# A change to a kernel

A Trainium2 kernel in Tile. Each change is traced through the code before it is run; then its result is given, and at the end why.

## The inputs

From the reference program:

~~~python
D_MODEL = 1024
BATCH = 1
SEQ = 512
DEPTH = 2
GRID_W = 64
CTX_LEN = 256
GDN_HEADS = 4
GDN_DK = 128
GDN_DV = 128
GDN_QK = GDN_HEADS * GDN_DK
GDN_V = GDN_HEADS * GDN_DV
GDN_CHUNK = 64
GDN_SHORT_CONV = 5
POOL_WINDOWS = (2, 4, 8, 16)
N_POOL = len(POOL_WINDOWS)
POOL_DIM = D_MODEL // 2
POOL_GROUP = POOL_DIM // N_POOL
E_K = GDN_QK
E_V = 2 * GDN_QK
E_GATE = E_V + GDN_V
E_POOL = E_GATE + GDN_V
E_SCAL = E_POOL + POOL_DIM
EVEN_IN = E_SCAL + 4 * GDN_HEADS
EVEN_MIX = GDN_V + POOL_DIM
SC_DIM = D_MODEL // 2
SC_WIDTH = 3
CF_DIM = D_MODEL // 2
CF_WIDTH = 31
ODD_IN = 3 * SC_DIM + 2 * CF_DIM
ODD_MIX = SC_DIM + CF_DIM
D_FF = ((8 * D_MODEL // 3 + 127) // 128) * 128
FFN_CONV = 3
ALPHA = (2 * DEPTH) ** 0.25
BETA = (8 * DEPTH) ** -0.25
LN_EPS = 1e-5
RMS_EPS = 1e-6
kernel_name = 'hybrid_gdn_pool_conv_diffusion_block'
_first_inputs = setup_inputs
_narrow_inputs = setup_inputs
~~~

The reference program's inputs, by name, type and shape:

~~~text
x: float32 [1, 512, 1024]
c: float32 [1, 1024]
ctx: float32 [1, 256, 1024]
c_ctx: float32 [1024]
ada_w: float32 [2, 1024, 6144]
ada_b: float32 [2, 6144]
ln_g: float32 [2, 2, 1024]
ln_b: float32 [2, 2, 1024]
even_w_in: float32 [1024, 2576]
even_w_out: float32 [1024, 1024]
gdn_conv_w: float32 [5, 1536]
gdn_a_log: float32 [2, 4]
gdn_dt_bias: float32 [2, 4]
gdn_norm_w: float32 [128]
pool_w: float32 [4, 128, 128]
pool_scale: float32 [512]
odd_w_in: float32 [1024, 2560]
odd_w_out: float32 [1024, 1024]
sconv_w: float32 [3, 512]
conf_conv_w: float32 [31, 512]
conf_ln_g: float32 [512]
conf_ln_b: float32 [512]
ffn_w_up: float32 [2, 1024, 5632]
ffn_conv_w: float32 [2, 3, 3, 2816]
ffn_w_down: float32 [2, 2816, 1024]
~~~

## The kernel

This version passes the check below. Parts that the changes do not touch are left out, as marked.

~~~python
import math
from contextlib import ExitStack
import concourse.bass as bass
import concourse.tile as tile
from concourse import mybir
from concourse._compat import with_exitstack
F32 = mybir.dt.float32
F32R = mybir.dt.float32r
AF = mybir.ActivationFunctionType
ALU = mybir.AluOpType
AX = mybir.AxisListType
P = 128
T = 512
C = 256
D = 1024
KD = D // P
H = 4
DFF = 2816
KF = DFF // P
NCH = 6
NCC = 2
ALPHA = 4.0 ** 0.25
LN_EPS = 1e-5
RMS_EPS = 1e-6
GW = 64
GR = T // GW
HALVES = ((0, 256), (256, 512))
WHOLE = ((0, 512),)
# ... lines 29 to 42 stand in the diff
SHARE_OUT = (0.35, 0.5)
SHARE_ODD = 0.1
SHARE_ADA = 0
# ... lines 46 to 52 stand in the diff
AHEAD = 3
ADA_FFN = 4
ADA0 = 2
ADA_RATE = 2
AHEAD_ODD = 4
BANKS = (4, 4)
EVEN_RINGS = ("0", "1")
# ... lines 60 to 67 stand in the diff
W1 = 1
W2 = 1
PD = 1
ADN = 3
REST_DVE = 0
LN_POOL = ()
LN_POOL_OUT = (3,)
LN_DVE = ()
OUT_ORDER = (0, 3, 1, 5, 6, 2, 7, 4)
FAR = 6
ODD = 'c0 c1 s0 c2 s1 c3 s2 s3'
PK, RAWS, SPLITS = 4, 4, 4
WK = [0, 1]
EARLY = 1
KT = 1
PIN_ADA = 0
BIG = ("p0", "p1", "late", "tmp")
BUFS = dict(p0=4, p1=4, late=4, tmp=5, kc=4, vc=2, vt=5, el=4, ec=2, mg=8, inv=10, z=3, at=2, n1=2, vn=2, kd=4, s0=2, s1=2,
            oo=8, osq=1, ada=4)
# ... lines 87 to 93 left out
def together(chains, n, each=None):
    active = []
    while chains or active:
        while chains and len(active) < n:
            active.append(chains.pop(0))
        for x in list(active):
            if next(x, 0) == 0:
                active.remove(x)
        if each:
            each()
class Kernel:
# ... lines 105 to 109 left out
    def pool(self, name, bufs=1, psum=False, ctx=None):
        kw = {"space": bass.MemoryType.PSUM} if psum else {}
        return (ctx or self.ctx).enter_context(self.tc.tile_pool(name=name, bufs=bufs, **kw))
    def constants(self):
        nc, a = self.nc, self.a
        cp = self.cp = self.pool("const")
        self.cvec = cp.tile([P, KD, 2], F32, name="cvec")
        nc.sync.dma_start(out=self.cvec, in_=a["cvec"])
        prm = cp.tile([P, a["prm"].shape[1]], F32, name="prm")
        nc.sync.dma_start(out=prm, in_=a["prm"])
        for name, (o, shape) in PARAMS.items():
            n = math.prod(shape)
            v = prm[:, o:o + n]
            if len(shape) == 2:
                v = v.rearrange("p (a b) -> p a b", b=shape[1])
            if len(shape) == 3:
                v = v.rearrange("p (a b c) -> p a b c", b=shape[1], c=shape[2])
            setattr(self, name, v)
        self.ones = cp.tile([P, P], F32, name="ones")
        nc.vector.memset(self.ones, 1.0)
        self.onesn = cp.tile([P, 2], F32, name="onesn")
        nc.vector.memset(self.onesn, 1.0 / D)
        self.eps = cp.tile([P, 2], F32, name="eps")
# ... lines 133 to 141 stand in the diff
        self.nc.sync.dma_start(out=raw[:, :n], in_=src)
        return raw[:, :n]
    def piece(self, raw, ring=None, pin=False):
        nc = self.nc
        n = raw.shape[-1]
        tile_ = ring or (lambda nm: self.wp.tile([P, PK * P], F32R, tag=nm, bufs=SPLITS, name=nm))
        hi, lo = tile_("w_hi"), tile_("w_lo")
        r = nc.scalar.copy(out=hi[:, :n], in_=raw)
        if pin:
            self.tc.keep_in_program_order(r)
        self.nl += self.share
        eng = nc.vector if self.nl >= 1 else nc.gpsimd
        self.nl %= 1
        r = eng.tensor_tensor(out=lo[:, :n], in0=raw, in1=hi[:, :n].bitcast(F32), op=SUB)
        if pin:
            self.tc.keep_in_program_order(r)
# ... lines 158 to 161 left out
    def weights(self, src, ring=None):
        return [w for raw in self.raws(src) for w in self.piece(raw, ring)]
    def products(self, srcs, ring, first):
        srcs = list(srcs)
        ps = []
        ws, self.ready = self.ready, []
        n = max(len(ws), 1)
        del srcs[:len(ws)]
        ws += [self.weights(srcs.pop(0), ring if i >= n else None) for i in range(len(ws), first)]
        for c0, c1 in HALVES:
            for i, w in enumerate(ws):
                if c0 == 0:
                    ps.append(self.mm("half_ps"))
                self.gemm(ps[i][:, c0:c1], w, self.uh, self.ul, c0, c1)
        def take():
            if ps:
                return ps.pop(0)
            p = self.mm("prod_ps")
# ... lines 180 to 182 left out
    def gemm(self, o, ws, xh, xl, c0, c1, tick=None, ks=None, pin=False, clear=True):
        nc = self.nc
        n = len(xh) if ks else len(ws)
        for k in ks or range(n):
            if tick and k % PK == 0:
                tick()
            wh, wl = ws[k]
            for i, (w, x) in enumerate(((wh, xh), (wh, xl), (wl, xh))):
                r = nc.tensor.matmul(out=o, lhsT=w, rhs=x[k][:, c0:c1], start=clear and k == i == 0,
                                     stop=k == n - 1 and i == 2, skip_group_check=pin)
                if pin:
                    self.tc.keep_in_program_order(r)
# ... lines 195 to 197 left out
        return self.ps.tile([P, T], F32, tag=f"bank{r}", bufs=BANKS[int(r)], name=name)
    def mm(self, name="mm"):
        return self.bank(self.rings[0], name)
    def gd(self, name="gd"):
        return self.bank(self.rings[1], name)
    def start(self, km):
        nc, a = self.nc, self.a
        tags = [t for t in ("p0", "p1", "late", "ec", "el", "mg", "vt") for _ in range(self.bufs[t])]
        htags = [t for t in ("kc", "vc", "n1", "at", "s0", "s1", "kd", "vn", "oo") for _ in range(self.bufs[t])]
        half = lambda i, dt, nm: self.ep.tile([P, C], dt, tag=htags[i], bufs=self.bufs[htags[i]], name=nm)
        aw, xi, ci, wk = [], [], [], {}
        for g in range(4):
            for k in range(KD):
                t = tags.pop(0) if g < 3 or k < 4 else "ada"
                w = (self.ada_tile(0) if t == "ada" else self.big("ada_w", t)[:, 0:T] if t in BIG else
                     self.t2(t, "ada_w").rearrange("p a b -> p (a b)"))
                nc.sync.dma_start(out=w, in_=a["ada0"][g, :, k])
                aw.append(w)
            for k in (2 * g, 2 * g + 1):
                xi.append([self.ep.tile([P, C], F32, tag="inv", bufs=self.bufs["inv"], name="x_in") for _ in HALVES])
                for x, (c0, c1) in zip(xi[k], HALVES):
                    nc.sync.dma_start(out=x, in_=a["xT"][:, k, c0:c1])
                ci.append(half(k, F32, "c_in"))
                nc.sync.dma_start(out=ci[k], in_=a["ctxT"][:, k])
            if g in WK:
                i = WK.index(g) * PK * P
                wk[g] = [self.raw(a["even_in"][4 + m][:, i:i + PK * P]) for m in range(2)]
        nc.sync.dma_start(out=km, in_=a["even_k"])
        self.ch = [half(8 + k, F32R, "ch") for k in range(KD)]
# ... lines 227 to 232 stand in the diff
        nc.scalar.dma_start(out=raw[:, :, 0:16], in_=a["w_scal"])
        self.split(raw[:, :, 0:16], wsc[:, :, 0:16], wsc[:, :, 16:32])
        m0 = self.cp.tile([P, 16, 2], F32, name="m0")
        ws = [[], []]
        pc = self.gd("qkv_ps")
        pre = [(self.mm("qkv_ps"), pc[:, C * m:C * m + C]) for m in range(2)]
        psc = [self.gd("scal_ps")[0:32, 0:n] for n in (T, C)]
        def keys(k):
            for m in range(2):
                self.gemm(pre[m][0], ws[m], self.ah, self.al, 0, T, ks=(k,), pin=True)
                self.gemm(pre[m][1], ws[m], self.ch, self.cl, 0, C, ks=(k,), pin=True, clear=m == 0)
        def ada(g, ps, ks):
            for k in ks:
                q = 32 * (k % 4)
                r = nc.tensor.matmul(out=ps[q:q + 2, :], lhsT=cs[:, k, :], rhs=aw[8 * g + k],
                                     start=k < 4, stop=k >= 4, skip_group_check=True)
                if PIN_ADA:
                    self.tc.keep_in_program_order(r)
        for g in range(4):
            ps = self.mm("ada_ps")
            nc.vector.memset(ps, 0.0)
            ada(g, ps, range(4))
# ... lines 255 to 258 left out
            ada(g, ps, range(4, 8))
            rows = self.big("ada_rows")[:, 0:T]
            nc.scalar.copy(out=rows, in_=ps)
# ... lines 262 to 265 left out
            pt = self.gd("ada_t")
            for j in range(4):
                r = nc.tensor.matmul(out=pt[:, 2 * j:2 * j + 2], lhsT=rows[:, j * P:(j + 1) * P], rhs=self.sel2,
                                     start=True, stop=True)
                if PIN_ADA:
                    self.tc.keep_in_program_order(r)
            ptv = pt[:, 0:8].rearrange("p (s n w) -> p s n w", s=2, n=2)
            for s in range(2):
                dst = m0[:, 8 * s + 2 * g:8 * s + 2 * g + 2, :]
                b = self.mb0[:, 8 * s + 2 * g:8 * s + 2 * g + 2]
                nc.vector.scalar_tensor_tensor(out=dst, in0=ptv[:, s], scalar=float(s), in1=b.broadcast_to([P, 2, 2]),
                                               op0=ADD, op1=ADD)
            for k in (2 * g, 2 * g + 1):
                parts = [(x, 0, self.ah[k][:, c0:c1], self.al[k][:, c0:c1]) for x, (c0, c1) in zip(xi[k], HALVES)]
                for i, (x, w, h, l) in enumerate([*parts, (ci[k], 1, self.ch[k], self.cl[k])]):
                    nc.vector.tensor_scalar(out=x, in0=x, scalar1=m0[:, 8 + k, w:w + 1], scalar2=m0[:, k, w:w + 1],
                                            op0=MUL, op1=ADD)
                    self.split(x, h, l, nc.vector if i else None)
            if g in wk:
                for m in range(2):
                    ws[m] += self.piece(wk[g][m], pin=True)
        self.scalars(psc, wsc, 3)
        keys(6)
        keys(7)
        return pre, psc
    def scalars(self, ps, w, g):
        for k in (2 * g, 2 * g + 1):
            for o, xh, xl in zip(ps, (self.ah, self.ch), (self.al, self.cl)):
                for i, x in enumerate((xh, xl)):
                    r = self.nc.tensor.matmul(out=o, lhsT=w[:, k, 0:32], rhs=x[k], start=k == i == 0,
                                              stop=k == KD - 1 and i == 1)
# ... lines 297 to 316 stand in the diff
        self.nc.vector.tensor_tensor(out=t, in0=t, in1=self.mbias[:, i0:i0 + n], op=ADD)
        return t
    def modulation(self, j, sh, sc, tag):
        nc = self.nc
        cols = self.cp.tile([P, 4, KD], F32, name=f"cols_{tag}")
        g, b = self.lng[:, j], self.lnb[:, j]
        nc.vector.scalar_tensor_tensor(out=cols[:, 0], in0=sc, scalar=1.0, in1=g, op0=ADD, op1=MUL)
        nc.vector.scalar_tensor_tensor(out=cols[:, 1], in0=sc, scalar=1.0, in1=b, op0=ADD, op1=MUL)
        nc.vector.tensor_tensor(out=cols[:, 1], in0=cols[:, 1], in1=sh, op=ADD)
        nc.vector.tensor_scalar(out=cols[:, 2], in0=g, scalar1=ALPHA, scalar2=None, op0=MUL)
        nc.vector.tensor_scalar(out=cols[:, 3], in0=b, scalar1=ALPHA, scalar2=None, op0=MUL)
        return cols
    def ln_partial(self, z, st, c0, c1, first, eng=None):
        nc = self.nc
        if not st:
# ... lines 332 to 343 left out
    def ln_stats(self, st, rest, c0, c1, ones, res):
# ... lines 345 to 347 left out
        pe = self.gd("ln_e")
        def sums(x, y, last):
            for e, t in enumerate((x, y)):
                for i in range(n):
                    nc.tensor.matmul(out=pe[:, 2 * (n * e + i):2 * (n * e + i) + 2], lhsT=t[:, i * P:(i + 1) * P],
                                     rhs=ones, start=e == 0 and i == 0 and not last, stop=last,
                                     skip_group_check=True)
        def wide(x):
            d = self.tp.tile([P, 4, P], F32, tag="lnd", bufs=2, name="ln_d")
            nc.vector.tensor_tensor(out=d[:, 0:n], in0=self.ident[:, None, :].broadcast_to([P, n, P]),
                                    in1=x.broadcast_to([P, n, P]), op=MUL)
            o = self.gd("ln_w")[:, 0:w]
            nc.tensor.matmul(out=o, lhsT=self.ones, rhs=d[:, 0:n].rearrange("p a b -> p (a b)"), start=True, stop=True)
            res.append(o)
# ... lines 362 to 384 left out
    def split(self, x, h, l, eng=None):
        nc = self.nc
        nc.scalar.copy(out=h, in_=x)
        (eng or nc.gpsimd).tensor_tensor(out=l, in0=x, in1=h.bitcast(F32), op=SUB)
    def ln_apply(self, zs, st, rest, half, cols, uh, ul):
# ... lines 390 to 394 left out
        for i, (x, op) in enumerate(zip(list(res), (SUB, MUL))):
            y = x
            if far:
                y = self.tp.tile([P, C], F32, tag="lnw", bufs=2, name="ln_sb")
                nc.scalar.copy(out=y, in_=x)
            for n, k in enumerate(OUT_ORDER if uh is None else range(KD)):
# ... lines 401 to 414 left out
                else:
                    u = self.tp.tile([P, C], F32, tag="u", bufs=3, name="ln_u")
                    nc.scalar.activation(out=u, in_=z, func=AF.Identity, scale=self.cols[cols][:, 0, k:k + 1],
                                         bias=self.cols[cols][:, 1, k:k + 1])
# ... lines 419 to 423 left out
    def residual(self, cols):
        for k in range(KD):
            self.nc.scalar.activation(out=self.zs[k], in_=self.zs[k], func=AF.Identity, scale=cols[:, 2, k:k + 1],
                                      bias=cols[:, 3, k:k + 1])
            yield 1
    def out_proj(self, src, nk, xh, xl, gt, cols, uh, ul, ahead=0, between=None, ring=None, first=()):
        nc, zs = self.nc, self.zs
        odd = cols == 2
        for _ in self.late:
            pass
        self.share = SHARE_OUT[odd] if nk == KD else SHARE
        last = LAST[odd] if nk == KD else LAST_FFN
# ... lines 436 to 438 left out
        def tile_(m, ws, c0, c1, tick=None, ps=None):
            if ps is None:
                ps = self.mm("out_ps")[:, c0:c1]
                self.gemm(ps, ws, xh, xl, c0, c1, tick=tick)
            nc.vector.scalar_tensor_tensor(out=zs[m][:, c0:c1], in0=ps, scalar=gt[:, m:m + 1], in1=zs[m][:, c0:c1],
                                           op0=MUL, op1=ADD)
        part = [self.mm("out_ps") for _ in range(ahead)]
        for i in (0, 1):
            for m in range(ahead):
                w = self.piece(self.raw(src[m][:, i * PK * P:(i + 1) * PK * P]))
                self.gemm(part[m], [None] * (i * PK) + w, xh, xl, 0, T, ks=range(i * PK, (i + 1) * PK))
        for m in range(KD - last):
            if m < ahead:
# ... lines 452 to 455 left out
            if between:
                between(m)
        norm = []
        if nk != KD:
            self.share = SHARE_DOWN
        tick = lambda: norm and next(norm[0], 0)
        ms = list(range(KD - last, KD))
        keep = {}
        for half in HALVES:
            for m in ms:
                ws = keep.pop(m, None) or (self.weights(src[m], ring) if ring else load(m))
                tile_(m, ws, *half, tick)
                if m != ms[-1]:
                    self.ln_partial(zs[m], st, *half, False, nc.vector if nk == KD and PD else None)
                if half == HALVES[0] and (ring or m == ms[-1] and nk * P <= PK * SPLITS * P):
                    keep[m] = ws
                if between:
                    between(m)
            norm.append(self.ln_apply(zs, st, zs[ms[-1]], half, cols, uh, ul))
            ms.reverse()
            if half == HALVES[0]:
                self.ready = [self.weights(x) for x in first]
        together(norm, 1)
        self.share = SHARE
        if cols is not None:
            self.late = self.residual(self.cols[cols])
    def ffn(self, layer, gt, cols):
        nc = self.nc
        with ExitStack() as ctx:
            fp = self.pool(f"ffn{layer}", ctx=ctx)
            ring = lambda nm: fp.tile([P, T], F32R, tag="h", bufs=2 * (KF - KD), name=nm)
            temp = lambda i, nm: fp.tile([P, T], F32, tag=("acc", "hid")[i], bufs=2, name=nm)
            self.ada_tile = lambda k: fp.tile([P, T], F32, tag="ada", bufs=ADA_FFN, name="ada_w")
            hh, hl = list(self.ah), list(self.al)
            up = self.a["ffn_up"]
            if layer == 0:
# ... lines 492 to 499 stand in the diff
                pa, pg = take(), take()
                if m >= KD:
                    hh.append(ring("hh"))
                    hl.append(ring("hl"))
                w = self.fconv[:, layer, m]
                acc = temp(0, "f_acc")
                nc.scalar.activation(out=acc, in_=pa, func=AF.Copy, scale=w[:, 4:5])
                av = acc.rearrange("p (r c) -> p r c", c=GW)
                sv = pa.rearrange("p (r c) -> p r c", c=GW)
                for dr in (-1, 0, 1):
                    for dc in (-1, 0, 1):
                        if dr == 0 and dc == 0:
                            continue
                        tap = 3 * (dr + 1) + dc + 1
                        r0, r1 = max(0, -dr), GR - max(0, dr)
                        q0, q1 = max(0, -dc), GW - max(0, dc)
                        o = av[:, r0:r1, q0:q1]
                        nc.vector.scalar_tensor_tensor(out=o, in0=sv[:, r0 + dr:r1 + dr, q0 + dc:q1 + dc],
                                                       scalar=w[:, tap:tap + 1], in1=o, op0=MUL, op1=ADD)
                nc.scalar.activation(out=acc, in_=acc, func=AF.Silu)
# ... lines 520 to 523 left out
                if layer == 0 and m >= ADA0:
                    self.ada_rest(int(ADA_RATE * (m + 1)) - int(ADA_RATE * m), True)
                if layer == 0 and m == KF - 1:
                    self.columns(1)
            def between(m):
                if layer == 0 and self.ada_next < 80:
                    self.ada_rest(min(ADN, 80 - self.ada_next), True)
                    if self.ada_next == 80:
                        self.columns(2)
            u = (None, None) if cols is None else (self.uh, self.ul)
            self.out_proj(self.a["ffn_down"][layer], KF, hh, hl, gt(), cols, *u, between=between)
            self.rings = RINGS
            self.crow_ps = None
    def even(self):
        nc, a = self.nc, self.a
        with ExitStack() as ctx:
            self.rings = EVEN_RINGS
            cp = self.pool("ctx", ctx=ctx)
            km = cp.tile([P, a["even_k"].shape[1]], F32, name="even_k")
            for name, (o, shape) in EVENS.items():
                v = km[:, o:o + math.prod(shape)]
                setattr(self, name, v if len(shape) == 1 else v.rearrange("p (a b) -> p a b", b=shape[1]))
            self.ep = self.pool("even", ctx=ctx)
            self.ada_tile = lambda k: self.ep.tile([P, T], F32, tag="ada", bufs=self.bufs["ada"], name="ada_w")
            first, scal = self.start(km)
# ... lines 549 to 561 stand in the diff
                t=lambda p: self.decays.__setitem__(p, self.decay(p)),
                n=lambda p: self.norms([ps[0], ps[1]] if p == 2 else [ps[p]]),
# ... lines 564 to 575 stand in the diff
                d=lambda p: together(self.gdn_out(p, ps[p]), 4),
            )
            for w in PLAN.split():
                steps[w[0]](int(w[1:]))
            for i, x in enumerate([*pooled, *self.gate]):
                self.split(x, self.ah[i], self.al[i], nc.vector if i % 2 else None)
        self.dbg("mixh", self.ah)
        self.dbg("mixl", self.al)
    def big(self, name, tag="tmp"):
        return self.ep.tile([P, T + 16], F32, tag=tag, bufs=self.bufs[tag], name=name)
    def t1(self, tag, name=None):
        return self.ep.tile([P, 2, P], F32, tag=tag, bufs=self.bufs[tag], name=name or tag)
    def t2(self, tag, name=None):
        return self.ep.tile([P, 4, P], F32, tag=tag, bufs=self.bufs[tag], name=name or tag)
    def gates(self, scal):
        nc, ep = self.nc, self.ep
        sm = lambda nm: ep.tile([P, NCH, 8], F32, name=f"sc_{nm}")
        s, y, e1, e2 = sm("s"), sm("y"), sm("e1"), sm("e2")
        self.beta, self.g = sm("beta"), sm("g")
        rows = [self.big("sc_rows")[0:32, 0:n] for n in (T, C)]
        for r, x in zip(rows, scal):
            nc.scalar.copy(out=r, in_=x)
        pt = self.gd("sc_t")
        for c in range(NCH):
            r, i = (rows[1], c) if c < NCC else (rows[0], c - NCC)
            nc.tensor.matmul(out=pt[:, 16 * c:16 * c + 16], lhsT=r[:, i * P:(i + 1) * P], rhs=self.id16[0:32],
                             start=True, stop=True)
        pv = pt[:, 0:NCH * 16].rearrange("p (c s) -> p c s", s=16)
        nc.vector.tensor_tensor(out=y, in0=pv[:, :, 8:16], in1=self.dtb[:, None, :].broadcast_to([P, NCH, 8]), op=ADD)
# ... lines 605 to 618 left out
        nc.scalar.activation(out=ea, in_=self.alog, func=AF.Exp)
        nc.vector.scalar_tensor_tensor(out=self.g, in0=q, scalar=-1.0, in1=ea[:, None, :].broadcast_to([P, NCH, 8]),
# ... lines 621 to 623 left out
        nc.vector.tensor_scalar(out=e1, in0=s, scalar1=0.0, scalar2=None, op0=ALU.min)
        nc.scalar.activation(out=e2, in_=s, func=AF.Abs)
        nc.scalar.activation(out=e1, in_=e1, func=AF.Exp)
# ... lines 627 to 629 left out
        nc.vector.tensor_tensor(out=self.beta, in0=e1, in1=e2, op=MUL)
        pc = self.gd("gc_ps")
        gf, gb = self.g[:, :, 0:4], self.g[:, :, 4:8]
        for i, (m, r) in enumerate(((0, gf), (1, gb), (2, gf), (3, gb))):
# ... lines 634 to 643 left out
        nc.vector.tensor_scalar(out=self.od, in0=self.ev, scalar1=-1.0, scalar2=1.0, op0=MUL, op1=ADD)
        self.dbg("beta", self.beta)
    def running(self):
        nc, ep = self.nc, self.ep
        big = lambda nm: self.big(nm)[0:8, 0:T]
        def reverse():
            ps = self.gd("rev_ps")
# ... lines 651 to 653 left out
        one = big("run_one")
        nc.gpsimd.memset(one, 1.0)
        nc.gpsimd.memset(one.rearrange("p (b i) -> p b i", i=16)[:, :, 0:1], 0.0)
        pb = self.gd("run_out")
        for c0, c1 in ((0, NCC), (NCC, NCH)):
            n = (c1 - c0) * P
            ps = self.gd("run_in")
            for c in range(c0, c1):
                nc.tensor.transpose(out=ps[0:8, (c - c0) * P:(c - c0 + 1) * P], in_=self.g[:, c], identity=self.ident)
            a, b = big("run_a")[:, 0:n], big("run_b")[:, 0:n]
            nc.vector.tensor_copy(out=a, in_=ps[0:8, 0:n])
            nc.vector.tensor_tensor_scan(out=b, data0=one[:, 0:n], data1=a, initial=0.0, op0=MUL, op1=ADD)
# ... lines 666 to 670 left out
            nc.vector.tensor_tensor(out=bv, in0=bv, in1=pr.broadcast_to([8, n // 64, 4, 16]), op=ADD)
# ... lines 672 to 674 left out
            for c in range(c0, c1):
                nc.tensor.transpose(out=pb[:, 8 * c:8 * c + 8], in_=a[:, (c - c0) * P:(c - c0 + 1) * P],
                                    identity=self.ident[0:8, 0:8])
        nc.vector.tensor_copy(out=self.g, in_=pb[:, 0:48].rearrange("p (c h) -> p c h", h=8))
        reverse()
    def qkv(self, m, lat, con, pre=None):
        nc, ep = self.nc, self.ep
        ws = pre or self.weights(self.a["even_in"][m])
        w = self.gconv[:, m]
        for x, h, l, n in ((con, self.ch, self.cl, C), (lat, self.ah, self.al, T)):
# ... lines 685 to 688 left out
            else:
                ps = self.mm("qkv_ps")
                self.gemm(ps[:, 0:n], ws, h, l, 0, n)
# ... lines 692 to 697 left out
            nc.scalar.activation(out=x, in_=x, func=AF.Silu)
    def hb(self, ap, n=P):
        return ap.broadcast_to([*ap.shape, n])
    def mask(self, m, n=4):
        return m[:, None, :].broadcast_to([P, n, P])
    def gd4(self, name):
        return self.gd(name).rearrange("p (q n) -> p q n", q=4)
# ... lines 705 to 707 left out
    def tokens(self, x, j, name):
        ps = self.gd4(name)
        for q in range(4):
            self.nc.tensor.transpose(out=ps[:, q], in_=self.chunk(x, 2 * j + q // 2, q % 2), identity=self.ident)
        return ps
    def lat(self, name, tag="tmp"):
        return [self.big(name, tag)[:, 0:T] for _ in range(2)]
    def con(self, tag):
        return [self.ep.tile([P, C], F32, tag=tag, bufs=self.bufs[tag], name=tag) for _ in range(2)]
    def small(self, name, shape, bufs=2):
# ... lines 718 to 724 left out
    def decay(self, p):
# ... lines 726 to 728 left out
        for j in range(3):
# ... lines 730 to 739 left out
            es.append(e)
        return es
    def systems(self, p, s):
# ... lines 743 to 747 left out
        for j in range(3):
# ... lines 749 to 760 left out
            s["m"].append(m)
        d16 = self.small("d16", [12, 16], 1)
        row = lambda m: m[:, None, :].broadcast_to([P, 12, 16])
# ... lines 764 to 780 left out
        for lv in range(3):
            nc.vector.tensor_scalar(out=bl[:, lv], in0=b2[:, 1], scalar1=self.od[:, lv:lv + 1], scalar2=None, op0=MUL)
            nc.vector.scalar_tensor_tensor(out=bl[:, lv], in0=b2[:, 0], scalar=self.ev[:, lv:lv + 1], in1=bl[:, lv],
# ... lines 784 to 786 left out
    def base_inverse(self, p, cb):
# ... lines 788 to 791 left out
        t5 = lambda nm: self.big(nm)[:, 0:T].rearrange("p (d r c) -> p d r c", d=2, r=16)
# ... lines 793 to 797 left out
        for r in range(14, -1, -1):
            m = 15 - r
            t = tm[w, :, 0:m * m].rearrange("p d (c i) -> p d c i", i=m)
            nc.vector.tensor_tensor(out=t, in0=a2[w, :, r, r + 1:16][:, :, None, :].broadcast_to([96, 2, m, m]),
# ... lines 802 to 816 left out
    def values(self, p, s):
# ... lines 818 to 822 left out
        for j in range(3):
# ... lines 824 to 826 left out
            s["vt"].append(vt)
    def inverses(self, p, s):
        s["g"] = [self.t2("mg", "g") for _ in range(3)]
        two = lambda x, c: x[c // 2][:, 2 * (c % 2):2 * (c % 2) + 2]
        return [self.inverse(two(s["m"], c), s["gc"][:, :, 2 * c:2 * c + 2], s["bl"][:, :, 2 * c:2 * c + 2],
                             two(s["g"], c)) for c in (0, 1, 2, 5, 3, 4)]
    def inverse(self, m, gc, bl, g):
# ... lines 834 to 836 left out
        mk4 = lambda m: mk(m)[:, None, :, :].broadcast_to([P, 2, 8, 16])
        gk = lambda k: gc[:, k][:, :, None, :].broadcast_to([P, 2, 8, 16])
        r1, r2, t = (self.t1("inv", nm) for nm in ("r1", "r2", "it"))
        for h in range(2):
            nc.vector.scalar_tensor_tensor(out=mk(r1[:, h]), in0=gc[:, 1, h][:, None, :].broadcast_to([P, 8, 16]),
# ... lines 842 to 844 left out
        for lv in range(3):
            pt = self.gd4("it_ps")
            for h in range(2):
                nc.tensor.matmul(out=pt[:, h], lhsT=m[:, h], rhs=r1[:, h], start=True, stop=True)
            if lv < 2:
                nc.vector.tensor_tensor(out=t, in0=pt[:, 0:2], in1=self.mask(self.lvl[:, lv], 2), op=MUL)
            else:
                nc.scalar.copy(out=t, in_=pt[:, 0:2])
# ... lines 853 to 861 left out
            for h in range(2):
                nc.tensor.transpose(out=ps[:, 2 + h], in_=g[:, h], identity=self.ident)
            yield 1
            for h in range(2):
                nc.vector.scalar_tensor_tensor(out=r1[:, h], in0=ps[:, 2 + h], scalar=bl[:, lv + 1, h:h + 1],
                                               in1=self.par[:, lv + 1], op0=MUL, op1=MUL)
            (nc.gpsimd if R2 else nc.vector).tensor_tensor(out=r2, in0=g, in1=self.mask(self.par[:, lv + 1], 2), op=MUL)
    def queries(self, p, s):
# ... lines 870 to 874 left out
        pn = self.gd("qn_ps")
        for h in range(2):
            sq = self.big("q_sq")[:, 0:T]
# ... lines 878 to 892 left out
    def gd2(self, name):
        return self.gd(name)[:, 0:2 * P].rearrange("p (h n) -> p h n", h=2)
    def recurrence(self, p, s):
        s["oo"], s["kd"] = {}, {}
        return [self.direction(p, s, d) for d in range(2)]
    def direction(self, p, s, d):
# ... lines 899 to 903 left out
        for i in range(NCH):
            c = order[d][i]
            j, q0 = c // 2, 2 * (c % 2)
            two = lambda x: x[j][:, q0:q0 + 2]
# ... lines 908 to 911 left out
            if i < NCH - 1:
                kds = s["kd"]
                if (d, c) not in kds:
                    for h in range(2):
                        nc.tensor.transpose(out=pk[:, 2 + h], in_=self.chunk(s["k"], c, h), identity=self.ident)
# ... lines 917 to 922 left out
            if i == 0:
                n1 = two(s["vt"])
            else:
# ... lines 926 to 928 left out
                n1 = self.t1("n1")
                for h in range(2):
                    nc.vector.scalar_tensor_tensor(out=n1[:, h], in0=pk[:, h],
                                                   scalar=self.eg[d][:, c, h0 + h:h0 + h + 1],
                                                   in1=s["vt"][j][:, q0 + h], op0=MUL, op1=SUB)
            yield 1
            ps = self.gd4("v_ps")
            for h in range(2):
                nc.tensor.matmul(out=ps[:, h], lhsT=z[:, h], rhs=n1[:, h], start=True, stop=True)
# ... lines 938 to 953 left out
            if c >= NCC:
# ... lines 955 to 963 left out
                if c not in oo:
                    oo[c] = self.t1("oo")
                    nc.scalar.copy(out=oo[c], in_=po)
# ... lines 967 to 979 left out
    def chunk_out(self, p, s, c, so):
# ... lines 981 to 991 left out
        ps = self.gd4("ot_ps")
        for h in range(2):
            nc.tensor.transpose(out=ps[:, h], in_=o[:, h], identity=self.ident)
# ... lines 995 to 999 left out
    def gating(self, h):
        ps = self.mm("gate_ps")
        self.gemm(ps, self.weights(self.a["even_in"][12 + h]), self.ah, self.al, 0, T)
        self.gate[h] = self.big("gate", "late")[:, 0:T]
        self.nc.scalar.activation(out=self.gate[h], in_=ps, func=AF.Silu)
    def pooling(self, g):
        nc = self.nc
        w = POOL_WINDOWS[g]
        ws = self.weights(self.a["even_in"][16 + g])
        ps = self.mm("pool_ps")
        self.gemm(ps, ws, self.ah, self.al, 0, T)
        b = self.big("pool_b")
        nc.gpsimd.memset(b[:, 0:8], 0.0)
        nc.gpsimd.memset(b[:, T + 8:T + 16], 0.0)
        nc.scalar.copy(out=b[:, 8:T + 8], in_=ps)
        s, n, step = b, T + 16, 1
        while step < w:
            q = self.big("pool_q")
            nc.gpsimd.tensor_tensor(out=q[:, 0:n - step], in0=s[:, 0:n - step], in1=s[:, step:n], op=ADD)
            s, n, step = q, n - step, 2 * step
        o = self.big("pool_o", "p0")[:, 0:T]
        u = 8 - w // 2
        nc.vector.scalar_tensor_tensor(out=o, in0=s[:, u:u + T], scalar=1.0 / w, in1=b[:, 8:T + 8], op0=MUL, op1=SUB)
        for t0, n, i0 in ((0, w // 2, 0), (T - w // 2 + 1, w // 2 - 1, 8)):
            if n:
                e = o[:, t0:t0 + n]
                nc.vector.tensor_tensor(out=e, in0=s[:, u + t0:u + t0 + n], in1=self.inv[:, g, i0:i0 + n], op=MUL)
                nc.vector.tensor_tensor(out=e, in0=e, in1=b[:, 8 + t0:8 + t0 + n], op=SUB)
        return o
    def pool_out(self, g, o):
        nc = self.nc
        ps = self.mm("pool_y")
        nc.tensor.matmul(out=ps, lhsT=self.poolw[:, g], rhs=o, start=True, stop=True)
        nc.scalar.activation(out=o, in_=ps, func=AF.Copy, scale=self.pools[:, g:g + 1])
    def odd(self):
# ... lines 1035 to 1037 left out
        with ExitStack() as ctx:
# ... lines 1039 to 1044 left out
            ring = lambda nm: op.tile([P, T], F32R, tag="w1", bufs=4 * max(LAST[1], FIRST[1] - 1), name=nm)
            cols = dict(c=lambda g: (16 + g, 12 + g), s=lambda g: (4 + g, 8 + g, g))
            take = self.products([a["odd_in"][i] for w in ODD.split() for i in cols[w[0]](int(w[1]))], ring, FIRST[1])
            def head(g):
# ... lines 1049 to 1054 left out
                nc.scalar.copy(out=z[:, 15:15 + T], in_=pa)
# ... lines 1056 to 1065 left out
            def taps(g, x, part):
# ... lines 1067 to 1077 left out
                cz.append(y)
                if g < 3:
                    self.ln_partial(y, st, 0, T, g == 0)
            def short(g):
                pc, ph = take(), take()
                sg = op.tile([P, T], F32, tag="sg", bufs=2, name="sc_sg")
                nc.scalar.copy(out=sg, in_=pc)
# ... lines 1085 to 1103 left out
                taps(g, x, 1)
                x = n
            short(3)
            res = []
            together([self.ln_stats(st, cz[3], 0, T, onesc, res)], 1)
            pm, pr = res
            for g in range(4):
                y = cz[g]
                nc.vector.tensor_tensor(out=y, in0=y, in1=pm, op=SUB)
                nc.vector.tensor_tensor(out=y, in0=y, in1=pr, op=MUL)
                nc.scalar.activation(out=y, in_=y, func=AF.Silu, scale=self.clg[:, g:g + 1], bias=self.clb[:, g:g + 1])
                self.split(y, mh[4 + g], ml[4 + g], nc.vector)
            self.dbg("mix1h", mh)
            self.rings = RINGS
            self.out_proj(a["odd_out"], KD, mh, ml, self.gt_m1, 2, self.uh, self.ul, ahead=AHEAD_ODD, ring=ring,
# ... lines 1119 to 1126 stand in the diff
            m = self.mods(32, 48, "mod_2")
            self.cols[1] = self.modulation(1, m[:, 0:8], m[:, 8:16], "m1")
            self.gt_m1, self.gt_f1 = m[:, 16:24], m[:, 40:48]
            self.cols[2] = self.modulation(2, m[:, 24:32], m[:, 32:40], "f1")
    def run(self):
        nc, a = self.nc, self.a
        self.share = SHARE_EVEN
        self.late = iter(())
        self.ready = []
        self.cols = {}
        self.constants()
        self.bufs = BUFS
        pa = self.pool("a")
        self.ah = [pa.tile([P, T], F32R, name=f"ah{k}") for k in range(KD)]
        self.al = [pa.tile([P, T], F32R, name=f"al{k}") for k in range(KD)]
        self.wp = self.pool("w")
        self.ps = self.pool("ps", psum=True)
        self.turn = {}
        self.even()
        if self.stop == "even":
            return
        self.rings = RINGS
        up = self.pool("u")
        self.uh = [up.tile([P, T], F32R, name=f"uh{k}") for k in range(KD)]
        self.ul = [up.tile([P, T], F32R, name=f"ul{k}") for k in range(KD)]
        self.tp = self.pool("tmp")
        zp = self.pool("z")
        self.zs = [zp.tile([P, T], F32, name=f"z{k}") for k in range(KD)]
# ... lines 1155 to 1172 stand in the diff
            return
        self.ffn(0, lambda: self.gt_f0, 1)
        self.dbg("xf0", self.zs)
        if self.stop == "ffn0":
            return
        self.odd()
        self.dbg("xm1", self.zs)
        if self.stop == "mix1":
            return
        self.ffn(1, lambda: self.gt_f1, None)
@with_exitstack
def body(ctx: ExitStack, tc: tile.TileContext, a, out, dbg=None, stop=None):
    Kernel(ctx, tc, a, out, dbg, stop).run()
def layout(inputs):
    import numpy as np
    f = {k: np.asarray(v) for k, v in inputs.items()}
    cc = np.ascontiguousarray
    def cols(w):
        return cc(w.reshape(-1, P).T)
    def tiles(w):
        k, m = w.shape
        return cc(w.reshape(k // P, P, m // P, P).transpose(2, 1, 0, 3).reshape(m // P, P, k))
    d = {}
    d["xT"] = cc(f["x"][0].T.reshape(KD, P, T).transpose(1, 0, 2))
    d["ctxT"] = cc(f["ctx"][0].T.reshape(KD, P, C).transpose(1, 0, 2))
    d["cvec"] = cc(np.stack([cols(f["c"][0]), cols(f["c_ctx"])], -1))
    d["crow"] = cc(f["c"])
# ... lines 1200 to 1206 stand in the diff
    d["odd_in"] = tiles(f["odd_w_in"])
    d["odd_out"] = tiles(f["odd_w_out"])
    d["ffn_up"] = cc(np.stack([tiles(w) for w in f["ffn_w_up"]]))
    d["ffn_down"] = cc(np.stack([tiles(w) for w in f["ffn_w_down"]]))
    i, j = np.arange(P)[:, None], np.arange(P)[None, :]
    one = np.float32
    wide = lambda x: np.broadcast_to(x.reshape(1, -1), (P, x.size))
    lv, pr, ev = [], [], []
    for s in (16, 32, 64):
        lv.append((i // (2 * s) == j // (2 * s)) & (i // s != j // s))
        pr.append((i // s == j // s) & np.where((i // s) % 2 == 0, j <= i, j >= i))
        ev.append((i // s) % 2 == 0)
    inv = np.ones((4, 16), one)
    for g, w in enumerate(POOL_WINDOWS):
        for n in range(w // 2):
            inv[g, n] = one(1) / one(n + w // 2)
        for n in range(w // 2 - 1):
# ... lines 1224 to 1233 stand in the diff
        lng=cols(f["ln_g"].reshape(-1)), lnb=cols(f["ln_b"].reshape(-1)),
        sconv=f["sconv_w"].T.reshape(4, P, 3).transpose(1, 0, 2),
        cconv=f["conf_conv_w"].T.reshape(4, P, 31).transpose(1, 0, 2), clg=cols(f["conf_ln_g"]),
        clb=cols(f["conf_ln_b"]), fconv=f["ffn_conv_w"].reshape(2, 9, KF, P).transpose(3, 0, 2, 1),
        normw=f["gdn_norm_w"][:, None], pools=cols(f["pool_scale"]), inv=wide(inv),
        tri=np.stack([i <= j, i >= j, i > j, i < j], 1), par=np.stack(pr, 1), lvl=np.stack(lv[:2], 1),
        blk=i // 16 == j // 16, rev=i + j == P - 1, poolw=f["pool_w"].transpose(1, 0, 2),
        id16=i % 16 == j[:, :16], up16=i % 16 < j[:, :16], low16=i % 16 > j[:, :16],
    )
    pack = lambda shapes: cc(np.concatenate([v[n].reshape(P, -1) for n, _ in shapes], 1, dtype=one))
    d["prm"], d["even_k"] = pack(PARAM_SHAPES), pack(EVEN_SHAPES)
    return d
def kernel(**inputs):
    import concourse.bacc as bacc
    import numpy as np
# ... lines 1249 to 1254 left out
    out = nc.dram_tensor("out_0_dram", (KD, P, T), F32, kind="ExternalOutput").ap()
# ... lines 1256 to 1259 left out
    return np.ascontiguousarray(y.reshape(1, D, T).transpose(0, 2, 1))
~~~

## The check

Each version is built for the chip and then run in the instruction-level simulator with its race detector on. The run must end, and the outputs must be finite and agree with the reference within bounds. A version can fail by a data race, a semaphore race, a deadlock, NaN or inf, wrong values, a read of memory that it has not written, or a refusal by the build. The simulator fills memory that was never written with NaN and refuses most reads of bytes that still belong to an earlier tile. Tile gives a tile its slot at its first write; tiles of one tag take their slots in the order in which the code first writes them, while other ready work may be reordered; a deadlock over slots is found when the kernel is built.

## Change 1, to the kernel above

~~~diff
--- before.py
+++ after.py
@@ -29,14 +29,14 @@
 POOL_WINDOWS = (2, 4, 8, 16)
 MUL, ADD, SUB = ALU.mult, ALU.add, ALU.subtract
 PARAM_SHAPES = (
-    ("ident", (P,)), ("sel2", (2,)), ("mb0", (16,)), ("gconv", (12, 5)), ("alog", (8,)), ("dtb", (8,)), ("ev", (3,)),
+    ("ident", (P,)), ("sel2", (2,)), ("sel6", (6,)), ("mb0", (16,)), ("gconv", (12, 5)), ("alog", (8,)), ("dtb", (8,)), ("ev", (3,)),
     ("mbias", (80,)), ("lng", (4, KD)), ("lnb", (4, KD)), ("sconv", (4, 3)),
     ("cconv", (4, 31)), ("clg", (4,)), ("clb", (4,)), ("fconv", (2, KF, 9)), ("normw", (1,)), ("pools", (4,)),
     ("inv", (4, 16)),
 )
 EVEN_SHAPES = (("tri", (4, P)), ("par", (3, P)), ("lvl", (2, P)), ("blk", (P,)), ("rev", (P,)), ("poolw", (4, P)),
                ("id16", (16,)), ("up16", (16,)), ("low16", (16,)))
-PLAN = 'b0 k0 k1 e0 q0 n0 e1 q1 v0 g0 i0 n1 v1 g1 x0 p0 p1 r1 p2 g2 w2 p3 w0 g3 w3 d0 w1 d1 a20'
+PLAN = 'b0 k0 k1 e0 q0 n0 e1 q1 v0 g0 i0 n1 v1 g1 x0 p0 p1 r1 p2 g2 w2 p3 w0 g3 a0 w3 d0 w1 d1'
 NI = 3
 NX = 4
 SHARE = 0.4
@@ -46,7 +46,7 @@
 SHARE_DOWN = 0.5
 LAST = (4, 4)
 LAST_FFN = 2
-ADE = 1
+NG = 6
 LATE2 = 3
 READY = (0, 2)
 FIRST = (3, 3, 3)
@@ -60,8 +60,7 @@
 RINGS = ("001", "1")
 RINGS_ODD = ("01", "1")
 RINGS_ADA = ("01", "1")
-AX0 = 12
-AX1 = 8
+ADA_EVERY = 3
 R2 = 1
 SHARE_EVEN = 0.1
 W0 = 0
@@ -133,9 +132,11 @@
         nc.vector.memset(self.eps[:, 0:1], LN_EPS)
         nc.vector.memset(self.eps[:, 1:2], RMS_EPS)
         self.mod = cp.tile([P, 2, 80], F32, name="mod")
-        self.ada_next = 0
+        self.mod0 = cp.tile([P, 24], F32, name="mod0")
+        self.csz = cp.tile([P, KD, 2 * NG], F32, name="csz")
+        self.quad = 0
+        self.ada_next = 24
         self.crow_ps = None
-        self.crow = cp.tile([P, D], F32, name="crow")
     def raw(self, src):
         n = src.shape[-1]
         raw = self.wp.tile([P, PK * P], F32, tag="raw", bufs=RAWS, name="w_raw")
@@ -227,6 +228,8 @@
         self.cl = [half(16 + k, F32R, "cl") for k in range(KD)]
         cs = self.cp.tile([P, KD, 2], F32, name="cs")
         nc.scalar.activation(out=cs, in_=self.cvec, func=AF.Silu)
+        nc.gpsimd.memset(self.csz, 0.0)
+        nc.gpsimd.tensor_copy(out=self.csz[:, :, NG:NG + 1], in_=cs[:, :, 0:1])
         raw, wsc = (self.ep.tile([P, C], dt, tag="z", bufs=self.bufs["z"], name=f"scal_{nm}") for nm, dt in
                     (("raw", F32), ("w", F32R)))
         raw, wsc = (x.rearrange("p (k m) -> p k m", k=KD) for x in (raw, wsc))
@@ -297,20 +300,47 @@
                     self.tc.keep_in_program_order(r)
     def ada_rest(self, n, pin=False):
         nc = self.nc
-        if self.ada_next == 0:
-            nc.sync.dma_start(out=self.crow, in_=self.a["crow"].broadcast_to([P, D]))
-            nc.scalar.activation(out=self.crow, in_=self.crow, func=AF.Silu)
         for i in range(self.ada_next, self.ada_next + n):
             for k in range(2):
                 w = self.ada_tile(k)
                 cs = slice(T * k, T * k + T)
-                nc.sync.dma_start(out=w, in_=self.a["ada1"][i][:, cs])
-                c = self.crow_ps[k] if self.crow_ps else self.crow[:, cs]
-                r = nc.vector.scalar_tensor_tensor(out=w, in0=w, scalar=1.0, in1=c, op0=MUL, op1=MUL,
+                nc.sync.dma_start(out=w, in_=self.a["ada1"][i - 24][:, cs])
+                r = nc.vector.scalar_tensor_tensor(out=w, in0=w, scalar=1.0, in1=self.crow_ps[k], op0=MUL, op1=MUL,
                                                    accum_out=self.mod[:, k, i:i + 1])
                 if pin:
                     self.tc.keep_in_program_order(r)
         self.ada_next += n
+    def ada_quad(self):
+        nc = self.nc
+        n = self.quad
+        if n == 2 * NG:
+            return
+        self.quad += 1
+        if n == 0:
+            self.ada_ps = self.mm("ada_ps")
+            nc.vector.memset(self.ada_ps, 0.0)
+        g, k0 = n // 2, 4 * (n % 2)
+        ws = []
+        for k in range(k0, k0 + 4):
+            ws.append(self.ada_tile(k))
+            nc.sync.dma_start(out=ws[-1], in_=self.a["ada2"][g, :, k])
+        for q, w in enumerate(ws):
+            r = nc.tensor.matmul(out=self.ada_ps[32 * q:32 * q + NG, :], lhsT=self.csz[:, k0 + q, NG - g:2 * NG - g], rhs=w,
+                                 start=n == 0, stop=n == 2 * NG - 1, skip_group_check=True)
+            self.tc.keep_in_program_order(r)
+    def ada_columns(self):
+        nc = self.nc
+        while self.quad < 2 * NG:
+            self.ada_quad()
+        rows = self.big("ada_rows")[:, 0:T]
+        nc.scalar.copy(out=rows, in_=self.ada_ps)
+        pt = self.gd("ada_t")
+        for j in range(4):
+            nc.tensor.matmul(out=pt[:, NG * j:NG * j + NG], lhsT=rows[:, j * P:(j + 1) * P], rhs=self.sel6,
+                             start=True, stop=True)
+        nc.vector.tensor_tensor(out=self.mod0.rearrange("p (g j) -> p j g", j=4),
+                                in0=pt[:, 0:4 * NG].rearrange("p (j g) -> p j g", g=NG),
+                                in1=self.mbias[:, 0:24].rearrange("p (g j) -> p j g", j=4), op=ADD)
     def mods(self, i0, n, name):
         t = self.cp.tile([P, n], F32, name=name)
         self.nc.vector.tensor_tensor(out=t, in0=self.mod[:, 0, i0:i0 + n], in1=self.mod[:, 1, i0:i0 + n], op=ADD)
@@ -492,8 +522,10 @@
                 self.rings = RINGS_ADA
                 self.share = SHARE_ADA
                 self.crow_ps = [self.bank(r, "crow_ps") for r in "01"]
+                crow = fp.tile([P, D], F32, name="crow")
+                nc.sync.dma_start(out=crow, in_=self.a["crow"].broadcast_to([P, D]))
                 for k, o in enumerate(self.crow_ps):
-                    nc.scalar.copy(out=o, in_=self.crow[:, T * k:T * k + T])
+                    nc.scalar.activation(out=o, in_=crow[:, T * k:T * k + T], func=AF.Silu)
             take = self.products([up[layer, KF * i + m] for m in range(KF) for i in range(2)], ring,
                                  FIRST[2 * layer])
             for m in range(KF):
@@ -549,13 +581,11 @@
             self.dp = ctx.enter_context(self.tc.tile_pool(name="scratch", bufs=1, space=bass.MemoryType.DRAM))
             self.gate = [None] * H
             ps, pooled, self.decays = {}, [], {}
-            left = [[AX0, AX1]]
-            def each(i):
-                def f():
-                    if left[0][i] and self.ada_next < 24:
-                        left[0][i] -= 1
-                        self.ada_rest(1, True)
-                return f
+            turns = [0]
+            def each():
+                turns[0] += 1
+                if turns[0] % ADA_EVERY == 0:
+                    self.ada_quad()
             steps = dict(
                 k=lambda p: ps.__setitem__(p, self.keys(p, None if p else first)),
                 b=lambda p: self.gates(scal),
@@ -564,12 +594,12 @@
                 e=lambda p: self.systems(p, ps[p]),
                 v=lambda p: self.values(p, ps[p]),
                 q=lambda p: self.queries(p, ps[p]),
-                i=lambda p: together(self.inverses(p, ps[p]), NI),
-                r=lambda p: together(self.recurrence(p, ps[p]), 2, each(1)),
-                x=lambda p: together(self.recurrence(0, ps[0]) + self.inverses(1, ps[1]), NX, each(0)),
+                i=lambda p: together(self.inverses(p, ps[p]), NI, each),
+                r=lambda p: together(self.recurrence(p, ps[p]), 2, each),
+                x=lambda p: together(self.recurrence(0, ps[0]) + self.inverses(1, ps[1]), NX, each),
                 y=lambda p: together(self.inverses(0, ps[0]) + self.inverses(1, ps[1]), NX),
                 z=lambda p: together(self.recurrence(0, ps[0]) + self.recurrence(1, ps[1]), 4),
-                a=lambda n: self.ada_rest(n - self.ada_next, True),
+                a=lambda n: self.ada_columns(),
                 g=lambda h: self.gating(h),
                 p=lambda g: pooled.append(self.pooling(g)),
                 w=lambda g: self.pool_out(g, pooled[g]),
@@ -1119,8 +1149,8 @@
                           first=[a["ffn_up"][1, i * KF] for i in range(READY[1])])
     def columns(self, part):
         if part == 0:
-            m = self.mods(8, 16, "mod_0")
-            self.cols[0] = self.modulation(0, m[:, 0:8], m[:, 8:16], "f0")
+            m = self.mod0
+            self.cols[0] = self.modulation(0, m[:, 8:16], m[:, 16:24], "f0")
         if part == 1:
             self.gt_f0 = self.mods(24, 8, "mod_1")
         if part == 2:
@@ -1155,18 +1185,13 @@
         for k in range(KD):
             nc.sync.dma_start(out=self.zs[k], in_=a["xT"][:, k])
             nc.scalar.activation(out=self.zs[k], in_=self.zs[k], func=AF.Copy, scale=ALPHA)
-        self.gt_m0 = self.mods(0, 8, "mod_g")
+        self.gt_m0 = self.mod0[:, 0:8]
+        self.columns(0)
         with ExitStack() as ctx:
             ap = self.pool("ada", ctx=ctx)
-            self.ada_tile = lambda k: ap.tile([P, T], F32, tag="ada", bufs=6, name="ada_w")
-            def between(m):
-                if self.ada_next < 24:
-                    self.ada_rest(min(ADE, 24 - self.ada_next))
-                    if self.ada_next >= 24:
-                        self.columns(0)
             ring = lambda nm: ap.tile([P, T], F32R, tag="w", bufs=4 * LAST[0], name=nm)
             self.out_proj(a["even_out"], KD, self.ah, self.al, self.gt_m0, 0, self.uh, self.ul,
-                          ahead=AHEAD, ring=ring, between=between,
+                          ahead=AHEAD, ring=ring,
                           first=[a["ffn_up"][0, i * KF] for i in range(READY[0])])
         self.dbg("xm0", self.zs)
         if self.stop == "mix0":
@@ -1200,7 +1225,8 @@
     w0, w1 = f["ada_w"]
     sh, sc = w0[:, :D].reshape(KD, P, 4, 256), w0[:, D:2 * D].reshape(KD, P, 4, 256)
     d["ada0"] = cc(np.concatenate([sh, sc], -1).transpose(2, 1, 0, 3))
-    d["ada1"] = cc(np.concatenate([w0[:, 2 * D:], w1], 1).T.reshape(80, P, D))
+    d["ada2"] = cc(w0[:, 2 * D:5 * D].reshape(KD, P, NG, T).transpose(2, 1, 0, 3))
+    d["ada1"] = cc(np.concatenate([w0[:, 5 * D:], w1], 1).T.reshape(56, P, D))
     d["even_in"] = tiles(f["even_w_in"][:, :2560])
     d["w_scal"] = cc(f["even_w_in"][:, 2560:].reshape(KD, P, 16).transpose(1, 0, 2))
     d["even_out"] = tiles(np.roll(f["even_w_out"], 512, 0))
@@ -1224,10 +1250,12 @@
             t = T - w // 2 + 1 + n
             inv[g, 8 + n] = one(1) / one(T - (t - w // 2))
     sel = np.zeros((P, 2), one)
+    sel6 = np.zeros((P, NG), one)
     for q in range(4):
+        sel6[32 * q:32 * q + NG] = np.eye(NG)
         sel[32 * q, 0] = sel[32 * q + 1, 1] = 1
     v = dict(
-        ident=i == j, sel2=sel, mb0=cols(f["ada_b"][0, :2 * D]),
+        ident=i == j, sel2=sel, sel6=sel6, mb0=cols(f["ada_b"][0, :2 * D]),
         gconv=f["gdn_conv_w"].T.reshape(12, P, 5).transpose(1, 0, 2), alog=wide(f["gdn_a_log"]),
         dtb=wide(f["gdn_dt_bias"]), ev=np.concatenate(ev, 1),
         mbias=cols(np.concatenate([f["ada_b"][0, 2 * D:], f["ada_b"][1]])),
~~~

### Trace

1. Hunks in order.
- `PARAM_SHAPES` gains `sel6` (6 columns of `prm`). `PLAN` drops `a20` and gains `a0` after `g3`. `ADE`, `AX0` and `AX1` go; `NG = 6` and `ADA_EVERY = 3` come.
- `constants`: `mod0` [128,24] and `csz` [128,8,12] appear, `self.crow` leaves, and `ada_next` starts at 24.
- `start`: a GpSimd memset of `csz` and a copy of `cs` column 0 into column 6.
- `ada_rest`: no crow load, index `i - 24`, always `crow_ps`. New are `ada_quad` (a held `mm` bank, tag `ada`, PE) and `ada_columns` (tag `tmp`, a `gd` bank).
- `ffn`: `crow` becomes a tile of `fp`, with Silu written straight to PSUM.
- `even`: one counter `each`, used by `i`, `r` and `x`.
- `columns(0)` reads `mod0`; `run` calls it before `out_proj`, which loses `between`.
- `layout`: new `ada2`, shorter `ada1`, and `sel6`.

2. Parameter packing. `sel6` is (128,6), and `pack` reshapes each entry to (P, -1), so 6 columns match `("sel6", (6,))`. `sel6[32 * q:32 * q + NG] = np.eye(NG)` fills 6 rows of each quadrant. The array is made before `v`, so the name exists when it is read.

3. `csz` contents. `memset(self.csz, 0.0)` writes all 96 elements, then `tensor_copy(out=self.csz[:, :, NG:NG + 1], in_=cs[:, :, 0:1])` writes column 6. Both run on GpSimd, SBUF only, which is legal. Same-partition work stays on one Q7 core, and Tile tracks the overlap. Is the ACT write of `cs` earlier? Yes, the activation stands on the line above. Columns 7 to 11 stay zero.

4. Window of the stationary operand: `csz[:, k0 + q, NG - g:2 * NG - g]`.
- g=0: columns 6..11, value at position 0.
- g=3: columns 3..8, value at position 3.
- g=5: columns 1..6, value at position 5.
So output row 32q+g receives group g and the other five rows receive exact zeros. The slice is never outside 12 columns.

5. Does the K accumulation keep its partial sums? n=0: g=0, k0=0, `start` true, four matmuls to partitions 0, 32, 64 and 96. By the Trainium skill's PSUM page, `first_mm` clears the bank only on the quadrants written, so these four starts do not clear each other. n=1: g=0, k0=4, no start, so row 32q adds k=q+4. n=2: g=1, k0=0, row 32q+1 held 0 from n=0 (bit set) and adds. n=11: g=5, k0=4, stop. Each start is the first PE write in its quadrant; later writes add. M=6 never leaves a quadrant.

6. Is every row of `ada_ps` written before the copy out? `nc.vector.memset(self.ada_ps, 0.0)` covers 128 partitions by 512 columns, and the matmuls overwrite 6 rows per quadrant. Rows 6 to 31 are 0.0 and meet zero rows of `sel6`. No NaN enters the sum. Vector writing and PE writing share the bank, but Tile orders same-bank pairs of two engines.

7. Matmul order among quads. If quad 1 overtook quad 0, quad 0's start would erase it. Both write the same rows, so a write-after-write dependency exists, and `keep_in_program_order(r)` pins them besides. MATMULs complete in program order on TensorE.

8. Held bank. `self.ada_ps = self.mm("ada_ps")` under `EVEN_RINGS` is tag `bank0`, four slots. It is first written in `i0` and last read in `a0`. Between these come `v1`, whose `qkv` calls take four `mm` tiles, and `g1`, `g2`, `g3`, `p0`..`p3`, `w2` and `w0`, each taking one `mm` tile. Could a later tile be forced onto the held slot? Slots come from a free pool, and `ffn` keeps two `crow_ps` tiles in the same tags across 22 trips while others turn over. Three slots suffice, since each of these users evacuates its tile without needing `ada_ps`. `start` holds `pre` only until `k0`, before any quad. Left-out lines might take `mm` tiles too, but nothing printed holds three.

9. Slots of `ada`. A quad writes four tiles by DMA; `bufs["ada"]` is 4. The quad's four DMAs come before its four matmuls, and it needs exactly 4. The next quad's first DMA waits for the earlier quad's matmuls, already issued in code. Their operands depend on nothing later. The last `start` users are `aw` 28..31, consumed by `ada(3, ...)`. No cycle forms.

10. Count of quads. `each` runs a quad on every third turn and returns at 12. If `i0`, `x0` and `r1` give fewer than 36 turns, `while self.quad < 2 * NG` in `ada_columns` finishes. Suppose it were called first with quad 0: the bank is still allocated there. After `a0`, only `w3`, `d0`, `w1` and `d1` remain, and `d` has no `each`.

11. `ada_columns`. `rows` takes one of five `tmp` slots; pooling temporaries are local and pooled outputs sit in `p0`. The matmul writes `pt[:, 6j:6j+6]` from K=128, M=128, N=6; four starts in one bank on disjoint columns, nothing accumulates, data is kept. `tensor_tensor` has in0 in PSUM and in1 in SBUF: one PSUM input, legal. Output index is 4g+j; input is column 6j+g; bias index 4g+j. Shapes are [128,4,6] on all three.

12. Weights. `w0[:, 2 * D:5 * D]` has 3072 = 6·512 columns; the transpose gives [6,128,8,512], so `[g, :, k]` is [128,512] with row k·128+p, matching `cvec` chunk k. Column 2D+512g+128j+p goes to mod0 index 4g+j. Hence 0..7 is the gate, 8..15 the shift and 16..23 the scale, as `columns(0)` now takes `m[:, 8:16]` and `m[:, 16:24]`. `ada1` has 1024+6144 = 7168 = 56·128 rows; i=24 reads row 0 and i=79 reads row 55.

13. Remaining `mod` readers: `mods(24, 8)` and `mods(32, 48)`. In `ffn`, m=2..21 adds 2 each, 24 to 64, so columns 24..31 exist before `columns(1)`. `between` adds 16 more in 6 of 10 calls, then `columns(2)`. Columns 0..23 of `mod` are unwritten, and no printed line reads them. Every `ada_rest` call sits where `crow_ps` is set.

14. `crow` in `fp`: DMA first, then ACT Silu to two fp32 [128,512] banks. The ACT read follows the DMA under Tile. Reused bytes of the closed `ada` pool make the DMA wait for `out_proj`, which needs nothing from it. In `out_proj`, `between=None` is guarded by `if between`.

15. Space. Even: 4096+32+64 = 4192 B leave (`crow`, `mod_g` and `mod_0`) and 96+384+24 = 504 B come. FFN 0: `crow` returns, net +408 B. Visible parts there: const about 6448, a 32768, w 24576, u 32768, z 16384, tmp at least 9216, ffn 57344+8192+8192+4096; total 199984 B of about 208 KiB. Left-out tiles of `tmp` are not visible, so the total stays open, with about 13 KB of room for them.

16. Weighing. No certain fault was met. The riskiest new access is the accumulation in `ada_ps` across many other PE instructions; `start=n == 0` with one quadrant per q, plus the pin, closes it. Residual risks are the held `bank0` slot and 408 B of space. The forecast is a pass.

Verdict before the run: it passes the check (chance of passing: 86 in 100).

### Result

The version passed the check.

## Why change 1 passed

A near version read memory that it had not written, or went out of bounds:

~~~text
RuntimeError: Attempt to read data for sbuf tensor crow_72 (id: 14) accessed memory that's uninitialized
~~~

From that version to this one:

~~~diff
--- before.py
+++ after.py
@@ -138,5 +138,4 @@
         self.ada_next = 24
         self.crow_ps = None
-        self.crow = cp.tile([P, D], F32, name="crow")
     def raw(self, src):
         n = src.shape[-1]
@@ -302,7 +301,4 @@
     def ada_rest(self, n, pin=False):
         nc = self.nc
-        if self.ada_next == 24:
-            nc.sync.dma_start(out=self.crow, in_=self.a["crow"].broadcast_to([P, D]))
-            nc.scalar.activation(out=self.crow, in_=self.crow, func=AF.Silu)
         for i in range(self.ada_next, self.ada_next + n):
             for k in range(2):
@@ -310,6 +306,5 @@
                 cs = slice(T * k, T * k + T)
                 nc.sync.dma_start(out=w, in_=self.a["ada1"][i - 24][:, cs])
-                c = self.crow_ps[k] if self.crow_ps else self.crow[:, cs]
-                r = nc.vector.scalar_tensor_tensor(out=w, in0=w, scalar=1.0, in1=c, op0=MUL, op1=MUL,
+                r = nc.vector.scalar_tensor_tensor(out=w, in0=w, scalar=1.0, in1=self.crow_ps[k], op0=MUL, op1=MUL,
                                                    accum_out=self.mod[:, k, i:i + 1])
                 if pin:
@@ -528,6 +523,8 @@
                 self.share = SHARE_ADA
                 self.crow_ps = [self.bank(r, "crow_ps") for r in "01"]
+                crow = fp.tile([P, D], F32, name="crow")
+                nc.sync.dma_start(out=crow, in_=self.a["crow"].broadcast_to([P, D]))
                 for k, o in enumerate(self.crow_ps):
-                    nc.scalar.copy(out=o, in_=self.crow[:, T * k:T * k + T])
+                    nc.scalar.activation(out=o, in_=crow[:, T * k:T * k + T], func=AF.Silu)
             take = self.products([up[layer, KF * i + m] for m in range(KF) for i in range(2)], ring,
                                  FIRST[2 * layer])
~~~

The easiest place to break was `crow`. `ffn` for layer 0 turns it into the two `crow_ps` banks before any `ada_rest` call.

In the near version the load and Silu stood in `ada_rest` under `if self.ada_next == 24`. `ffn` first ran `nc.scalar.copy(out=o, in_=self.crow[:, T * k:T * k + T])`, and the first `ada_rest` came only at `m >= ADA0`. The new plan and `out_proj` no longer call `ada_rest` earlier. The ACT copy therefore read bytes that nothing had written, and the message names `crow_72`. The message does not name the reading instruction, but in the printed code that copy is the only reader of `self.crow` that stands before the load.

Here `nc.sync.dma_start(out=crow, in_=self.a["crow"].broadcast_to([P, D]))` stands directly before the Silu activations into `crow_ps`. Tile makes the read wait for that DMA. In the kernel before the change, `a20` and `each` called `ada_rest` from `ada_next == 0` inside `even`, so `crow` was filled long before `ffn`.

The rule, from the message and the check, is that a read such as this ACT copy's needs a write of the same tile earlier in the code. Tile orders accesses that exist; it does not move a later load ahead of an earlier read.

The shared `ada_ps` bank also holds: `start=n == 0` clears the bits once per quadrant, before any partial sum exists, and zero columns of `csz` leave other groups' rows unchanged.

On a chip. No chip run of this version is shown, and a pass in the simulator leaves that open.

The trace in hindsight. The forecast was right. Step 14 decided the near version's risk with "DMA first, then ACT Silu", and step 13 placed every `ada_rest` call after `crow_ps` is set. Steps 4, 5 and 12 closed the accumulation and the index map. Recounted: 12 quads; `ada_next` 24 to 64 over 20 trips, then 16 more in 6 of 10 calls; 56 rows of `ada1`; a visible total of 199984 bytes. Step 8 (three remaining `bank0` slots suffice) and step 15 (the space total) rested partly on left-out lines; the passing build settles both for this version.

To carry over. When a change removes the early calls of a function that also loads a buffer on its first call, look for the first remaining reader of that buffer and check that the load stands before it in the code.
